# A change to a kernel

A Trainium2 kernel in raw Bass. Each change is traced through the code before it is run; then its result is given, and at the end why.

## The inputs

From the reference program:

~~~python
D_MODEL = 1024
BATCH = 1
SEQ = 256
DEPTH = 2
CHUNK = 64
N_MIXERS = 2
N_LAYERS_A = (DEPTH + 1) // 2
N_LAYERS_B = DEPTH // 2
A_HEADS = 8
A_HEAD_DIM = 64
A_V_DIM = 2 * A_HEAD_DIM
Q_BLOCK = 128
T5_BUCKETS = 32
T5_MAX_DIST = 1024
B_HEADS = 16
B_HEAD_DIM = D_MODEL // B_HEADS
LEFT_CHUNKS = 8
BAND = (LEFT_CHUNKS + 1) * CHUNK
MAX_REL = 256
N_EXPERTS = 16
N_GROUPS = 4
E_PER_GROUP = N_EXPERTS // N_GROUPS
TOPK_GROUPS = 1
TOP_K = 2
D_FF_EXPERT = 512
NORM_EPS = 1e-6
NEG_INF = -1e30
DEPTH_2 = 1
GRID_W = 64
CTX_LEN = 256
HEAD_DIM = 64
EPS = 1e-6
A_WIDTH = D_MODEL // 4
A_HEADS_2 = A_WIDTH // HEAD_DIM
A_CHUNK = 128
B_WIDTH = D_MODEL // 2
B_HEADS_2 = B_WIDTH // HEAD_DIM
B_KV_HEADS = 2
B_GROUP = B_HEADS_2 // B_KV_HEADS
B_KV_WIDTH = B_KV_HEADS * HEAD_DIM
ROPE_AXIS_DIM = HEAD_DIM // 2
ROPE_BASE = 10000.0
C_WIDTH = D_MODEL // 4
C_HEADS = C_WIDTH // HEAD_DIM
C_CHUNK = 64
MIX_WIDTH = A_WIDTH + B_WIDTH + C_WIDTH
OFF_B = 2 * A_WIDTH
OFF_KV = OFF_B + B_WIDTH
def setup_inputs(seed=0):
    out = dict(first_inputs(seed))
    for name, value in second_inputs(seed + 1).items():
        if name != "x":
            out[name + "_2"] = value
    return out
def setup_inputs(seed=0):
    import zlib
    import numpy as np
    out = dict(_drawn_inputs(seed))
    spreads = {}
    factors = {'norm_mix_g': 4.008,
     'a_q_gain': 5.161,
     'a_k_gain': 3.963,
     'a_subln_g': 2.673,
     'b_q_gain': 8.0,
     'b_k_gain': 8.0,
     'b_rel_bias': 4.716,
     'ctx_2': 4.488,
     'b_mod_2': 3.204,
     'norm1_w_2': 8.0,
     'b_s_2': 8.0,
     'q_norm_w_2': 8.0,
     'k_norm_w_2': 8.0,
     'hgrn_norm_w_2': 8.0,
     'norm2_w_2': 4.99,
     'b_grp_2': 7.396,
     'b_exp_2': 45.439}
    for name, (base, spread) in spreads.items():
        noise = np.random.default_rng([zlib.crc32(name.encode()), seed]).standard_normal(out[name].shape)
        drawn = base * np.exp(spread * noise) if base else spread * noise
        out[name] = __import__('jax').numpy.asarray(drawn.astype(out[name].dtype))
    for name, factor in factors.items():
        out[name] = (out[name] * factor).astype(out[name].dtype)
    return out
~~~

## The kernel

This version passes the check below. Parts that the changes do not touch are left out, as marked.

~~~python
from contextlib import ExitStack
import math
import numpy as np
# ... lines 4 to 9 stand in the diff
ACT = mybir.ActivationFunctionType
AX = mybir.AxisListType
P = 128
D = 1024
KT = D // P
S = 256
TT = S // P
FF = 512
FT = FF // P
CHUNK = 512
NSLOT = 6
SLOTS = 64
ROUNDS = S // SLOTS
# ... lines 23 to 32 left out
EXPERTS = (16, 16, 32)
# ... lines 34 to 39 left out
N_VEC = V_GAIN + 8
C_ID, C_ONE, C_PICK = 0, 128, 256
# ... lines 42 to 97 left out
def make_turn():
    at = {}
    def turn(sem, n=1):
        at[sem.name] = at.get(sem.name, 0) + n
        return at[sem.name]
    return turn
def program(nc, x, c, ada_w, ada_b, norm_mix_g, norm_ffn_g, t5_bias, a_w_qkv, a_q_gain, a_k_gain, a_lambda,
# ... lines 105 to 108 left out
    with ExitStack() as ctx:
        def sb(name, shape, dt=F32):
            return ctx.enter_context(nc.sbuf_tensor(name, shape, dt))
        def sem(name):
            return ctx.enter_context(nc.semaphore(name))
        ring = [sb(f"ring{s}", [P, KT * CHUNK]) for s in range(NSLOT)]
        xT = sb("xT", [P, KT, S])
        hh = sb("hh", [P, KT, 2 * S])
        sq = sb("sq", [P, KT * S])
# ... lines 118 to 128 left out
        rt, rstd = sb("rt", [P, S]), sb("rstd", [P, S])
        rw, rb = sb("rw", [P, KT, 16]), sb("rb", [P, 16])
        rw2, rb2 = sb("rw2", [P, KT, 36]), sb("rb2", [P, 36])
        eps, spare = sb("eps", [P, 1]), sb("spare", [1, 1])
# ... lines 133 to 139 stand in the diff
            v = arena[:, at:at + n]
            if len(shape) == 2:
                v = v.rearrange("p (a b) -> p a b", a=shape[0])
            elif len(shape) == 3:
                v = v.rearrange("p (a b c) -> p a b c", a=shape[0], b=shape[1])
            elif len(shape) == 4:
                v = v.rearrange("p (a b c d) -> p a b c d", a=shape[0], b=shape[1], c=shape[2])
            return v
# ... lines 148 to 157 left out
        s_sb = view(10240, 3, 2, P + S)
        probT = [view(12544 + 1024 * n, 2, 2, S) for n in range(2)]
        h_tok = view(0, TT, D)
        x_sel = view(2048, KT, 2 * SLOTS)
# ... lines 162 to 171 stand in the diff
        ws = view(9348, 4, P)
        bs = arena[0:1, 9860:10372]
        cT = view(10372, KT, S)
        uT, vm = view(0, 2, S), view(512, TT, S)
# ... lines 176 to 192 left out
        shift_row = arena[:, 12544:13056]
        rstd_tok = stat[:, 3, 0:TT]
        LK = z
# ... lines 196 to 201 stand in the diff
            return K(C_SEL + 30 - 2 * n, 32)
        ident, ones = K(C_ID), K(C_ONE)
# ... lines 204 to 210 left out
        scaled_router = [modrow[:, P:P + KT * (n + 1)].rearrange("p (k e) -> p k e", k=KT) for n in WIDTH]
        router_ps = [b[7][0:1, P:P + 16], b[7][0:1, P:P + 16], b[5][0:1, 0:36]]
# ... lines 213 to 220 stand in the diff
        table_in, out_done = sem("table_in"), sem("out_done")
        full = [sem(f"slot_full{s}") for s in range(NSLOT)]
        dve_step, act_step = sem("dve_step"), sem("act_step")
        turned, vec_step, csil_ready = sem("turned"), sem("vec_step"), sem("csil_ready")
        row_ps, row_ready, col_ready = sem("row_ps"), sem("row_ready"), sem("col_ready")
        x_ready, mod_rows, modrow_ready = sem("x_ready"), sem("mod_rows"), sem("modrow_ready")
        mod_cols, mod_ready = sem("mod_cols"), sem("mod_ready")
        sq_ready, ssq_ps, rt_ready, h_ready = sem("sq_ready"), sem("ssq_ps"), sem("rt_ready"), sem("h_ready")
        xn_ready = sem("xn_ready")
        rs_ready, bc_ps, norm_ready = (sem(n) for n in ("rs_ready", "bc_ps", "norm_ready"))
        proj_ps, evac = sem("proj_ps"), sem("evac")
        o_sums, o_rt, o_rs = sem("o_sums"), sem("o_rt"), sem("o_rs")
        scores_ps, s_added, max_ready, exp_ready, prob_ready = (sem(n) for n in ("scores_ps", "s_added", "max_ready", "exp_ready", "prob_ready"))
        turn_ps, probT_ready, pv_ps, o_ready = (sem(n) for n in ("turn_ps", "probT_ready", "pv_ps", "o_ready"))
        out_proj, x_half, x_attn = sem("out_proj"), sem("x_half"), sem("x_attn")
        logits_ps, h_turned, h_tok_ready = sem("logits_ps"), sem("h_turned"), sem("h_tok_ready")
        score_ready, mask_ready, rank_ps, n_ready = (sem(n) for n in ("score_ready", "mask_ready", "rank_ps", "n_ready"))
        in_proj, in_ready = sem("in_proj"), sem("in_ready")
        vm_ready, mix_ps, ymix_ready = sem("vm_ready"), sem("mix_ps"), sem("ymix_ready")
        prod_ready, sc_ps, sc_ready, dm_ready = (sem(n) for n in ("prod_ready", "sc_ps", "sc_ready", "dm_ready"))
        keys_turned, key_tok_ready, pool_step = sem("keys_turned"), sem("key_tok_ready"), sem("pool_step")
        update_ps, state_ready = sem("update_ps"), sem("state_ready")
        out_ps, dmT_ready, zero_ready, qq_exp = sem("out_ps"), sem("dmT_ready"), sem("zero_ready"), sem("qq_exp")
        arg_ready, prod_exp = sem("arg_ready"), sem("prod_exp")
        gap_ready, gap_exp = sem("gap_ready"), sem("gap_exp")
# ... lines 246 to 258 stand in the diff
        QKV, W_O = (a_w_qkv[0], b_w_qkv[0], w_in_2[0]), (a_w_o[0], b_w_o[0], w_out_2[0])
        GATE_W = (moe_w_gate[0], moe_w_gate[1], w1_2[0])
        UP_W = (moe_w_up[0], moe_w_up[1], w3_2[0])
        DOWN_W = (moe_w_down[0], moe_w_down[1], w2_2[0])
# ... lines 263 to 314 left out
        def moe_slot(l, a, m):
            return (moe_at[l] + 2 * m + a) % NSLOT
# ... lines 317 to 342 left out
        const(rw2[:, :, 0:GROUPS], w_grp_2[0].rearrange("(k p) e -> p k e", p=P))
        const(rw2[:, :, GROUPS:36], w_exp_2[0].rearrange("(k p) e -> p k e", p=P))
# ... lines 345 to 350 stand in the diff
            sp.dma_start(cst[:, 0:N_EARLY], cst_d[:, 0:N_EARLY]).then_inc(x_in, 16)
            for dst, src in cond_loads:
                sp.dma_start(dst, src).then_inc(x_in, 16)
            sp.dma_start(sq[:, :].rearrange("p (t d) -> p t d", t=TT),
                         x[0].rearrange("(t p) d -> p t d", p=P)).then_inc(x_in, 16)
            def load(n):
                src, _, _ = chunks[n]
                if n >= NSLOT and n - NSLOT not in fenced:
                    _, used, value = chunks[n - NSLOT]
                    sp.wait_ge(used, value)
                k = src.shape[1]
                s = slot_of_chunk(n)
# ... lines 363 to 382 stand in the diff
                sp.dma_start(ws, w_s_2[0].rearrange("h t s -> t h s")).then_inc(table_in, 16)
                sp.dma_start(bs, b_s_2.rearrange("a h t -> a (h t)")).then_inc(table_in, 16)
            def experts(l):
                E, M = EXPERTS[l], MOE[l]
                for m in range(3):
                    if l == 1 and m == 1:
                        load_hybrid()
                    for a in range(2):
                        n = moe_at[l] + 2 * m + a - NSLOT
                        _, used, value = chunks[n]
# ... lines 393 to 413 stand in the diff
            for n in range(6):
                load(n)
            sp.dma_start(cst[:, N_EARLY:N_CST], cst_d[:, N_EARLY:N_CST]).then_inc(table_in, 16)
            for n in range(6, 11):
                load(n)
            sp.wait_ge(t5_row, turn(t5_row))
            sp.dma_start(t5_dram, t5row).then_inc(t5_out, 16)
            sp.wait_ge(t5_out, 16)
            sp.dma_start(bias[:, 0:8, :], bass.AP(t5_dram.tensor, 0, [[1, P], [512, 8], [1, S]])).then_inc(bias_in, 16)
            for n in range(11, 18):
                load(n)
            for dst, src in const_loads:
                sp.dma_start(dst, src, allow_slow_non_contiguous=True).then_inc(const_in, 16)
# ... lines 427 to 430 left out
            sp.wait_ge(MOE[0]["added"], more_rounds[0] * (EXPERTS[0] // 2 * 4) + (EXPERTS[0] // 2 * 4 + 2))
            sp.dma_start(bias[:, :, :], bass.AP(b_rel_bias.tensor, 1, [[1, P], [513, 16], [1, S]])).then_inc(bias_in, 16)
# ... lines 433 to 436 left out
            sp.wait_ge(arg_ready, 2 * SUB)
            load(out_at[2][0])
            sp.wait_ge(out_ps, 1)
            load(out_at[2][1])
            experts(2)
            for t in range(TT):
                sp.wait_ge(out_tok, 2 * (t + 1))
# ... lines 444 to 452 stand in the diff
            return slice(m * HEAD, (m + 1) * HEAD)
        def mod_window(g):
# ... lines 455 to 462 left out
        def mod_products(g):
            n = PRODUCTS.get(g, KT)
            parts = [(k, k % 4) for k in range(n)]
            return parts if n == KT else parts + [(n, g % 4 if n == 0 else 3)]
        def quarter_ends(batch, last):
            seen = {}
            for g in (reversed(batch) if last else batch):
                for k, q in (reversed(mod_products(g)) if last else mod_products(g)):
                    seen.setdefault(q, (g, k))
# ... lines 472 to 477 stand in the diff
        nlk = slot[:, 4 * (S + 1):4 * (S + 1) + 8 * S].rearrange("p (h a b t) -> p h a b t", h=2, a=2, b=2)
        lks = nlk[:, 0]
        state = ring[slot_of_chunk(out_at[2][1])][:, :].rearrange("p (d h j v) -> p d h j v", d=2, h=2, j=NSUB)
# ... lines 481 to 519 left out
        def _(pe):
            turn = make_turn()
            mm = nc.tensor.matmul
            def chunk_in(n):
                s = slot_of_chunk(n)
                pe.wait_ge(full[s], 16 * (n // NSLOT + 1))
# ... lines 526 to 605 left out
            def attention_layer(l):
# ... lines 607 to 612 left out
                def project(i, n):
                    bank_free(i)
                    w = chunk_in(at[n])
                    s4 = (i - 2, i - 6, 0, i - 11, i - 15)[(i >= 6) + (i >= 10) + (i >= 11) + (i >= 15)]
                    for k in range(KT):
                        if i == 2:
                            pe.wait_ge(h_ready, turn(h_ready))
                        last = mm(b[i % 2][:, 0:S], w[:, k, cols(s4)], hh[:, k, 0:S], start=(k == 0), stop=(k == KT - 1))
                    last.then_inc(proj_ps, 1)
# ... lines 622 to 627 left out
                def sums(i):
# ... lines 629 to 634 left out
                def spread(v, group):
# ... lines 636 to 824 left out
            def route(l):
                E = EXPERTS[l]
# ... lines 827 to 845 left out
                mm(b[7][:, E:2 * E], ones, mask[:, 0, :], start=False, stop=True).then_inc(rank_ps, 1)
                affine_by_row(l)
                for t in range(TT):
                    last = mm(b[4][:, 0:E], ones, mask[:, t, :], start=(t == 0), stop=(t == TT - 1))
# ... lines 850 to 935 stand in the diff
                        last = nc.tensor.transpose(b[first + k // 2][:, cols(k % 2 * TT + t)], src(t, k), ident)
                    if k % 2 == 1:
                        last.then_inc(last_sem, 1)
            def hybrid():
                x0, x1 = b[4], b[5]
                def part(o, n, mms, first=0, last_k=KT):
# ... lines 942 to 1018 left out
                def steps(i):
# ... lines 1020 to 1279 left out
            rest = N_VEC - P
# ... lines 1281 to 1322 left out
        def _(act):
# ... lines 1324 to 1330 left out
            def shift(at, by):
                for k in range(KT):
                    act.wait_ge(xn_ready, turn(xn_ready))
                    fn(hh[:, k, at:at + S], sq[:, k * S:(k + 1) * S], ACT.Identity, bias=by[:, k:k + 1],
                       scale=1.0).then_inc(h_ready, 1)
# ... lines 1336 to 1365 left out
            def attention_layer(l):
                base, heads = 22 * l, 8 * l
                maps = 1 if l == 0 else 2
                def queries(i, h):
                    act.wait_ge(proj_ps, base + i + 1)
                    src = blocks(b[i % 2][:, 0:S])
# ... lines 1372 to 1410 left out
                def out_root(group):
                    act.wait_ge(o_sums, group + 1)
                    fn(rt_o[:, :], b[6][:, 0:S], ACT.Sqrt, bias=eps[:, :], scale=1.0 / P).then_inc(o_rt, 1)
                for t in range(TT):
                    first_value_copy(t)
                for i in range(4):
                    queries(2 + i, i)
                    if l == 0 and i == 0:
                        act.wait_ge(vec_ps, 4)
                        fn(t5row, b[5][0:8, :], ACT.Copy).then_inc(t5_row, 1)
# ... lines 1421 to 1463 left out
                mods_copy(2 * l + 3)
            def route(l):
# ... lines 1466 to 1485 stand in the diff
                    for k in range(4):
                        last = fn(x_sel[:, k, :], b[0][:, cols(k)], ACT.Identity, bias=affine_rows[:, 1, k:k + 1],
                                  scale=affine_rows[:, 0, k:k + 1])
                    last.then_inc(M["sel_a"], 1)
                act.wait_ge(col_ready, AFFINE_ROWS[l])
                act.wait_ge(M["gathered"], 1)
                first()
                act.wait_ge(n_ready, l + 1)
                m = act.value_load(nit[0:1, 0:1], min_val=1, max_val=ROUNDS * EXPERTS[l] // 2 - 1)
# ... lines 1495 to 1512 stand in the diff
                act.wait_ge(M["added"], m * 4 + 6)
            def hybrid():
                zz = z.rearrange("p a b t -> p (a b t)")
                def take(dst, src, idx, f=ACT.Copy):
                    act.wait_ge(in_proj, idx + 1)
                    fn(dst, src, f).then_inc(in_ready, 1)
                def decay_in(idx, at):
                    take(z[:, idx % 4 // 2, idx % 2, at:at + S], b[idx % 4][:, 0:S], idx)
                def query(j):
                    act.wait_ge(in_proj, 18 + j)
                    src = b[5 - j % 2][:, 0:S]
                    fn(q2[:, j, :], src, ACT.Copy)
                    fn(sq_q[:, j, :], src, ACT.Square).then_inc(in_ready, 1)
                def keys_doubled(g):
                    act.wait_ge(bc_ps, 47 + g)
                    fn(kd[:, g, :], b[4 + g], ACT.Copy).then_inc(in_ready, 1)
# ... lines 1529 to 1546 left out
                def heads_out(p_):
                    act.wait_ge(pv_ps, 16 + p_ + 1)
                    fn(ymix[:, 2 + p_, :], b[7][:, 0:S], ACT.Copy).then_inc(o_ready, 1)
                def turned_scores(w):
# ... lines 1551 to 1553 left out
                    fn(dmT[:, w % 2], b[(5, 4, 4, 5)[w]].rearrange("p (n t) -> p n t", n=4), ACT.Copy).then_inc(dmT_ready, 1)
# ... lines 1555 to 1564 left out
                fn(sq[:, :], zz, ACT.Abs).then_inc(act_step, 1)
# ... lines 1566 to 1698 left out
        def _(pool):
# ... lines 1700 to 1731 left out
        def _(dve):
            turn = make_turn()
            steps = [0]
            tt, ts, stt = nc.vector.tensor_tensor, nc.vector.tensor_scalar, nc.vector.scalar_tensor_tensor
            def then(ins):
                steps[0] += 1
                ins.then_inc(dve_step, 1)
                dve.wait_ge(dve_step, steps[0])
# ... lines 1740 to 1751 left out
            def mods_add(batch):
                dve.wait_ge(mod_cols, batch + 1)
                o = b[7][:, 0:P].rearrange("p (s j) -> p j s", s=4)
                part = lambda a: a.rearrange("p (n s) -> p n s", s=4)
# ... lines 1756 to 1758 left out
                def scale(dst, shifts, v):
# ... lines 1760 to 1828 left out
            def attention_layer(l):
# ... lines 1830 to 1938 left out
                for c in range(KT):
                    dve.wait_ge(out_proj, 16 * l + 8 + c + 1)
# ... lines 1941 to 1947 left out
            def choose(l, sel):
                E = EXPERTS[l]
# ... lines 1950 to 1957 left out
                chosen = r["index"][:, :, 0:2].rearrange("p t n -> p n t").unsqueeze(3).broadcast_to([P, 2, TT, E])
                then(tt(r["hots"], ie, chosen, ALU.is_equal))
                tt(route_mask(l), r["hot"][0], r["hot"][1], ALU.add).then_inc(mask_ready, 1)
# ... lines 1961 to 1975 stand in the diff
                turn(rt_ready)
                nc.vector.memset(r["masked"], NEG)
                nc.vector.memset(r["g8"], FAR)
# ... lines 1979 to 1986 stand in the diff
                    g = r["sel"].rearrange("p t (g e) -> p (t g) e", g=GROUPS)
                    s6 = r["sums"]
# ... lines 1989 to 1996 left out
                    gate = r["gate"]
                    then(tt(gate, mask, score, ALU.mult))
                    then(nc.vector.tensor_reduce(r["total"], gate, AX.X, ALU.add))
# ... lines 2000 to 2006 stand in the diff
                    then(last)
                    then(nc.vector.tensor_copy(r["g8"][:, :, 0:GROUPS], lg[:, :, 0:GROUPS]))
# ... lines 2009 to 2012 left out
                    tt(route_gap[:, :, 4:5], r["best"][:, :, 1:2], r["best"][:, :, 0:1], ALU.subtract).then_inc(gap_ready, 1)
# ... lines 2014 to 2020 left out
                    gate = r["gate"]
                    then(tt(gate, r["hot"][0], r["inv"].unsqueeze(2).broadcast_to([P, TT, E]), ALU.mult))
                    then(tt(r["hot"][1], r["hot"][1], r["inv1"].unsqueeze(2).broadcast_to([P, TT, E]), ALU.mult))
                    then(tt(gate, gate, r["hot"][1], ALU.add))
                dve.wait_ge(rank_ps, turn(rank_ps))
# ... lines 2026 to 2034 stand in the diff
                then(ts(r["steps"], K(C_IOTA + 1, ROUNDS - 1), float(SLOTS), None, ALU.mult))
# ... lines 2036 to 2041 stand in the diff
                for n in range(ROUNDS):
                    ts(slot_of[:, :, n * E:(n + 1) * E], r["masked"], -float(SLOTS) * n, None, ALU.add)
# ... lines 2044 to 2093 stand in the diff
                    pair_of(i, False)
                pair_of(m, True)
                if l == 0:
                    dve.wait_ge(M["added"], m * 4 + 6)
                if l == 1:
                    dve.wait_ge(M["added"], m * 4 + 6)
            def hybrid():
# ... lines 2101 to 2141 left out
                tt(qq, qq, qh.unsqueeze(1).broadcast_to([P, 2, 2, S]), ALU.mult).then_inc(decays_ready, 1)
# ... lines 2143 to 2332 left out
    for i, (shape, dtype) in enumerate(_OUTS):
# ... lines 2334 to 2337 left out
~~~

## The check

Each version is built for the chip and then run in the instruction-level simulator with its race detector on. The run must end, and the outputs must be finite and agree with the reference within bounds. A version can fail by a data race, a semaphore race, a deadlock, NaN or inf, wrong values, a read of memory that it has not written, or a refusal by the build. The simulator fills memory that was never written with NaN and refuses most reads of bytes that still belong to an earlier tile.

## Change 1, to the kernel above

~~~diff
--- before.py
+++ after.py
@@ -4,6 +4,7 @@
 import concourse.bass as bass
 from concourse import mybir
 F32 = mybir.dt.float32
+BF16 = mybir.dt.bfloat16
 I32 = mybir.dt.int32
 U32 = mybir.dt.uint32
 ALU = mybir.AluOpType
@@ -133,7 +134,7 @@
         nlam = sb("nlam", [P, 1])
         lift = sb("lift", [1, 37])
         stat = sb("stat", [P, 4, 12])
-        nit = sb("nit", [P, 2], I32)
+        nit = sb("nit", [P, 3], I32)
         arena = sb("arena", [P, 14592])
         def view(at, *shape):
             n = int(np.prod(shape))
@@ -162,10 +163,14 @@
         hid, hidT = view(3072, FF), view(3584, FT, 2 * SLOTS)
         gate_act = sq[:, 0:FF]
         y_sel = view(4096, D)
+        y_part = arena[:, 0:3 * D // 2].bitcast(BF16).rearrange("p (n d) -> p n d", n=3)
         pick = view(5120, TT, 2 * SLOTS)
-        pick_g = view(5376, TT, 2 * SLOTS)
-        spread_g = view(5632, S)
-        pick_n = view(5888, TT, 2 * SLOTS)
+        spread = arena[:, 5376:5504].bitcast(BF16)
+        pick_part = arena[:, 5504:5632].bitcast(BF16).rearrange("p (t s) -> p t s", t=TT)
+        gate_part = arena[:, 5632:6022].bitcast(BF16).rearrange("p (n t e) -> p n t e", n=3, t=TT)
+        gate_now = arena[:, 6024:6030].bitcast(BF16).rearrange("p (n t a) -> p n t a", n=3, t=TT)
+        gate_col = view(6032, 1)
+        ident_part = arena[:, 6040:6104].bitcast(BF16)
         slot_of, gate_of = view(6144, TT, 130), view(6404, TT, 130)
         r0 = 6664
         ctx_tok = view(7300, TT, D)
@@ -196,6 +201,13 @@
         lnb = sq[:, :].rearrange("p (a b c) -> p a b c", a=2, b=2)
         oT = hh[:, :, S:2 * S]
         ymix = hh[:, :, 0:S]
+        by_part = lambda a: a.bitcast(BF16).rearrange("p (n t k c) -> p n t k c", n=a.shape[1] // D, t=TT, c=P)
+        halves = ymix.bitcast(BF16).rearrange("p k (n c) -> p n k c", c=P)
+        lowest, top, lower = by_part(arena[:, 12420:13444]), by_part(sq[:, 512:1536]), by_part(arena[:, 12544:14592])
+        def tok_part(l, n, t):
+            if l == 1:
+                return lowest[:, 0, t] if n == 2 else halves[:, 2 * n + t]
+            return top[:, 0, t] if n == 0 else lower[:, n - 1, t]
         def K(at, n=P, rows=P):
             return cst[0:rows, at:at + n]
         def heads_to(n):
@@ -213,8 +225,8 @@
         eight_ids = y_sel
         affine_ps = b[4][:, S:S + P]
         TOKEN_ROOTS, ROUTER_ROW, SHIFT_ROWS = (1, 5), (3, 6, 7), (2, 4)
-        TOKEN_SCALE, ROUTER_SCALED, LOGIT_SCALE, SHIFT_COLS = (1, 6), (2, 7, 10), (3, 8), (None, 5)
-        EIGHT_READY, AFFINE_ROWS = (2, 7, 11), (4, 9, 12)
+        TOKEN_SCALE, ROUTER_SCALED, LOGIT_SCALE, SHIFT_COLS = (1, 6), (2, 7, 10), (3, 8, 12), (None, 5)
+        EIGHT_READY, AFFINE_ROWS = (2, 7, 11), (4, 9, 13)
         t5_dram = nc.dram_tensor("t5_rows", (8, 512), F32, kind="Internal").ap()
         vec_in, const_in, x_in = sem("vec_in"), sem("const_in"), sem("x_in")
         t5_row, t5_out, bias_in = sem("t5_row"), sem("t5_out"), sem("bias_in")
@@ -246,13 +258,14 @@
         vec_ps, vm_sums, vm_rt = sem("vec_ps"), sem("vm_sums"), sem("vm_rt")
         dm_ps, ln_ready, log_ready, decays_ready = sem("dm_ps"), sem("ln_ready"), sem("log_ready"), sem("decays_ready")
         out_tok = sem("out_tok")
+        top_ready, parts_ready = sem("top_ready"), sem("parts_ready")
         MOE = []
         for l in range(3):
             MOE.append({n: sem(f"{n}_{l}") for n in (
-                "pick_ready", "pickg_ready", "gathered", "sel_a", "sel_b", "gate_ps", "silu_ready", "up_ps",
-                "hid_ready", "turned_ps", "hidT_ready", "down_ps", "y_a", "y_b", "comb_ps", "added")})
-            MOE[l]["done"] = ((MOE[l]["gate_ps"], 2), (MOE[l]["up_ps"], 2), (MOE[l]["down_ps"], 3))
-            MOE[l]["full"] = [[sem(f"{n}_full{h}_{l}") for h in range(2)] for n in ("gate", "up", "down")]
+                "pick_ready", "gathered", "sel_a", "sel_b", "gate_ps", "gate_ready", "spread_ps", "up_ps",
+                "hid_ready", "hid_turned", "hidT_ready", "down_ps", "y_top", "y_rest", "comb_ps", "added")})
+            MOE[l]["done"] = (MOE[l]["gate_ps"], MOE[l]["up_ps"], MOE[l]["down_ps"])
+            MOE[l]["full"] = [[sem(f"{n}_full{h}_{l}") for h in range(parts)] for n, parts in (("gate", 1), ("up", 1), ("down", 1))]
         def columns(w, n):
             return w[:, n * CHUNK:(n + 1) * CHUNK].rearrange("(k p) n -> p k n", p=P)
         MOD_W = (ada_w[0], ada_w[1], w_mod_2[0])
@@ -345,6 +358,15 @@
         const(rb2[:, 0:GROUPS], b_grp_2[0].partition_broadcast(P))
         const(rb2[:, GROUPS:36], b_exp_2[0].partition_broadcast(P))
         block = ctx.enter_context(nc.Block())
+        R8 = [ring[s][:, :].rearrange("p (k n) -> p k n", k=KT) for s in range(NSLOT)]
+        R4 = [ring[s][:, :].rearrange("p (k n) -> p k n", k=FT) for s in range(NSLOT)]
+        spare_slots = (view(8448, KT, CHUNK), hh[:, :, :])
+        DOWN_STEPS = 2
+        def expert_slot(l, a, m, is_odd):
+            s = moe_slot(l, a, m)
+            if m == 0 and l != 1 and is_odd:
+                return spare_slots[a]
+            return (R4 if m == 2 else R8)[s]
         @block.sync
         def _(sp):
             turn = make_turn()
@@ -363,20 +385,38 @@
                 sp.dma_start(ring[s][:, :].rearrange("p (k n) -> p k n", k=k), src).then_inc(full[s], 16)
             fenced = set()
             more_rounds = [None] * 3
-            def expert(l, a, m, e, h):
-                s = moe_slot(l, a, m)
-                w = (GATE_W, UP_W, DOWN_W)[m][l]
-                n = (FT if m == 2 else KT) // 2
-                src = w[bass.ds(e, 1)].rearrange("a (p k) n -> p (a k) n", p=P)
-                dst = ring[s][:, :].rearrange("p (k n) -> p k n", k=2 * n)
-                sp.dma_start(dst[:, h * n:(h + 1) * n, :], src[:, h * n:(h + 1) * n, :]).then_inc(MOE[l]["full"][m][h], 16)
-            def pair_loads(l, i, before):
-                for m in range(3):
-                    done, steps = MOE[l]["done"][m]
-                    for h in range(2):
-                        sp.wait_ge(done, before * steps - (steps - 1 if h == 0 else 0))
-                        for a in range(2):
-                            expert(l, a, m, 2 * i + a, h)
+            def expert(l, a, m, i, is_odd):
+                dst = expert_slot(l, a, m, is_odd)
+                n = (FT if m == 2 else KT)
+                src = (GATE_W, UP_W, DOWN_W)[m][l][bass.ds(2 * i + a, 1)].rearrange("a (p k) n -> p (a k) n", p=P)
+                parts = MOE[l]["full"][m]
+                n //= len(parts)
+                for h, part in enumerate(parts):
+                    sp.dma_start(dst[:, h * n:(h + 1) * n, :], src[:, h * n:(h + 1) * n, :]).then_inc(part, 16)
+            def both(l, m, i, is_odd=0):
+                for a in range(2):
+                    expert(l, a, m, i, is_odd)
+            def following(l, i, is_odd, gates):
+                gate, up, down = MOE[l]["done"]
+                if gates and l != 1:
+                    sp.wait_ge(gate, i + 1)
+                    both(l, 0, i + 2, is_odd)
+                if l == 1:
+                    sp.wait_ge(gate, i + 1)
+                    both(l, 0, i + 1)
+                sp.wait_ge(up, i + 1)
+                both(l, 1, i + 1)
+                sp.wait_ge(down, DOWN_STEPS * i + DOWN_STEPS)
+                both(l, 2, i + 1)
+            def further(l, r, i, is_odd):
+                gate, up, down = MOE[l]["done"]
+                at = r * (EXPERTS[l] // 2) + i + EXPERTS[l] // 2
+                sp.wait_ge(gate, at if l == 1 else at - 1)
+                both(l, 0, i, is_odd)
+                sp.wait_ge(up, at)
+                both(l, 1, i)
+                sp.wait_ge(down, DOWN_STEPS * at)
+                both(l, 2, i)
             def load_hybrid():
                 sp.wait_ge(s_added, 16)
                 sp.dma_start(ctx_tok, ctx_2[0].rearrange("(t p) d -> p t d", p=P)).then_inc(table_in, 16)
@@ -393,21 +433,28 @@
                         sp.wait_ge(used, value)
                         if l == 2 and m + a == 0:
                             sp.wait_ge(update_ps, 4)
-                        for h in range(2):
-                            expert(l, a, m, a, h)
-                with sp.Fori(1, E // 2) as i:
-                    pair_loads(l, i, i)
+                        expert(l, a, m, 0, 0)
+                if l != 1:
+                    sp.wait_ge(out_proj, 16 * l + 16)
+                    both(l, 0, 1, 1)
+                with sp.Fori(0, E // 4 - 1) as j:
+                    following(l, 2 * j, 0, True)
+                    following(l, 2 * j + 1, 1, True)
+                following(l, E // 2 - 2, 0, False)
                 sp.wait_ge(n_ready, turn(n_ready))
                 more = sp.value_load(nit[0:1, 1:2], min_val=0, max_val=ROUNDS - 1)
                 with sp.If(more > 0):
                     with sp.Fori(0, more) as r:
-                        with sp.Fori(0, E // 2) as i:
-                            pair_loads(l, i, r * (E // 2) + i + E // 2)
+                        with sp.Fori(0, E // 4) as j:
+                            further(l, r, 2 * j, 0)
+                            further(l, r, 2 * j + 1, 1)
                 more_rounds[l] = more
             def after_experts(l, n, loads):
                 for k in range(NSLOT):
-                    done, steps = MOE[l]["done"][k // 2]
-                    sp.wait_ge(done, more_rounds[l] * (EXPERTS[l] // 2 * steps) + EXPERTS[l] // 2 * steps)
+                    steps = (1, 1, DOWN_STEPS)[k // 2]
+                    early = 1 if k < 2 and l != 1 else 0
+                    sp.wait_ge(MOE[l]["done"][k // 2],
+                               more_rounds[l] * (EXPERTS[l] // 2 * steps) + (EXPERTS[l] // 2 * steps - early))
                     fenced.add(n + k - NSLOT)
                     if k < loads:
                         load(n + k)
@@ -444,9 +491,7 @@
                 sp.dma_start(out[0, t * P:(t + 1) * P, :], sq[:, t * D:(t + 1) * D]).then_inc(out_done, 16)
             sp.wait_ge(out_done, 16 * TT)
         score2_pair = lambda u: pair[0 if u == 0 else (u - 1) % 2]
-        sums = (b[7], b[4], b[3], b[7])
-        R8 = [ring[s][:, :].rearrange("p (k n) -> p k n", k=KT) for s in range(NSLOT)]
-        R4 = [ring[s][:, :].rearrange("p (k n) -> p k n", k=FT) for s in range(NSLOT)]
+        sums, sums_last = (b[7], b[4], b[0], b[1]), (b[7], b[4], b[3], b[2])
         def cols(t):
             return slice(t * P, (t + 1) * P)
         def half(m):
@@ -472,6 +517,7 @@
             return set(seen.values())
         reverse = lambda a: a.rearrange("p (t i) -> p t i", t=TT)[:, :, ::-1]
         blocks = lambda a: a.rearrange("p (t i) -> p t i", t=TT)
+        by_block = lambda a: a.rearrange("p (k c) -> p k c", c=P)
         at_q = lambda qt: slice(0, P) if qt == 0 else slice(P, P + S)
         slot = ring[slot_of_chunk(in_at)]
         bpad = slot[:, 0:4 * (S + 1)].rearrange("p (a b t) -> p a b t", a=2, b=2)
@@ -850,86 +896,103 @@
                 last.then_inc(rank_ps, 1)
             def experts(l):
                 M = MOE[l]
+                def gather_first(part):
+                    for k in range(4 * part, 4 * part + 4):
+                        for t in range(TT):
+                            last = mm(b[part][:, cols(k % 4)], h_tok[:, t, cols(k)], pick[:, t, :],
+                                      start=(t == 0), stop=(t == TT - 1))
+                    last.then_inc(M["gathered"], 1)
                 def gather(part):
                     for k in range(4 * part, 4 * part + 4):
-                        for t in range(TT):
-                            last = mm(b[part][:, cols(k % 4)], h_tok[:, t, cols(k)], pick_n[:, t, :],
-                                      start=(t == 0), stop=(t == TT - 1))
+                        for n in range(3):
+                            for t in range(TT):
+                                last = mm(b[part][:, cols(k % 4)], tok_part(l, n, t)[:, k, :], pick_part[:, t, :],
+                                          start=(n + t == 0), stop=(n == 2 and t == TT - 1))
                     last.then_inc(M["gathered"], 1)
-                def project(i, m):
+                def project(i, m, is_odd=0):
                     for k in range(KT):
-                        if k % 4 == 0:
-                            pe.wait_ge(M["full"][m][k // 4], 32 * i + 32)
-                        if m == 1 and k == 0:
-                            pe.wait_ge(M["added"], 4 * i + 1)
+                        if k == 0:
+                            pe.wait_ge(M["full"][m][0], 32 * i + 32)
+                        if m == 0 and k == 0:
+                            pe.wait_ge(M["sel_a"], i + 1)
                         if m == 0 and k == 4:
                             pe.wait_ge(M["sel_b"], i + 1)
                         for a in range(2):
-                            last = mm(b[2 + m][half(a), :], x_sel[:, k, half(a)], R8[moe_slot(l, a, m)][:, k, :],
+                            last = mm(b[2 + m][half(a), :], x_sel[:, k, half(a)], expert_slot(l, a, m, is_odd)[:, k, :],
                                       start=(k == 0), stop=(k == KT - 1))
-                        if k % 4 == 3:
-                            last.then_inc(M["up_ps" if m else "gate_ps"], 1)
+                    last.then_inc(M["up_ps" if m else "gate_ps"], 1)
+                def spread_out(i):
+                    pe.wait_ge(M["pick_ready"], 2 * i + 3)
+                    for t in range(TT):
+                        mm(b[6][:, cols(t)], pick_part[:, t, :], ident_part, start=True, stop=True)
+                    for t in range(TT):
+                        for n in range(3):
+                            for a in range(2):
+                                last = mm(b[6][half(a), S:S + 1], pick_part[:, t, half(a)], gate_now[:, n, t, a:a + 1],
+                                          start=(n + t == 0), stop=(n == 2 and t == TT - 1))
+                    last.then_inc(M["spread_ps"], 1)
                 def down(i):
-                    for h in range(2):
-                        pe.wait_ge(M["full"][2][h], 32 * i + 32)
-                        for n in range(2):
-                            for f in (2 * h, 2 * h + 1):
-                                for a in range(2):
-                                    last = mm(b[5 + n][half(a), :], hidT[:, f, half(a)],
-                                              R4[moe_slot(l, a, 2)][:, f, n * 512:(n + 1) * 512],
-                                              start=(f == 0), stop=(f == FT - 1))
-                            if h + n >= 1:
-                                last.then_inc(M["down_ps"], 1)
+                    pe.wait_ge(M["full"][2][0], 32 * i + 32)
+                    for n in range(2):
+                        for f in range(FT):
+                            for a in range(2):
+                                last = mm(b[5 + n][half(a), :], hidT[:, f, half(a)],
+                                          R4[moe_slot(l, a, 2)][:, f, n * 512:(n + 1) * 512],
+                                          start=(f == 0), stop=(f == FT - 1))
+                        last.then_inc(M["down_ps"], 1)
+                def combine(i, banks):
+                    pe.wait_ge(M["added"], 4 * i + 2)
+                    for r in range(4):
+                        if r % 2 == 0:
+                            pe.wait_ge(M["y_rest"], 4 * i + 2 + r)
+                        for k in range(2):
+                            for n in range(3):
+                                last = mm(banks[r][:, k * S:(k + 1) * S], y_part[:, n, cols(2 * r + k)], spread,
+                                          start=(n == 0), stop=(n == 2))
+                        last.then_inc(M["comb_ps"], 1)
                 pe.wait_ge(h_tok_ready, turn(h_tok_ready, 4))
-                pe.wait_ge(M["pick_ready"], 2)
-                gather(0)
-                gather(1)
+                pe.wait_ge(M["pick_ready"], 1)
+                gather_first(0)
+                gather_first(1)
                 pe.wait_ge(n_ready, l + 1)
                 if l == 1:
                     summed_squares(28)
-                m = pe.value_load(nit[0:1, 0:1], min_val=1, max_val=ROUNDS * EXPERTS[l] // 2 - 1)
-                def pair_of(i, last_pair):
-                    pe.wait_ge(M["sel_a"], i + 1)
-                    project(i, 0)
+                m = pe.value_load(nit[0:1, 2:3], min_val=1, max_val=ROUNDS * EXPERTS[l] // 4 - 1)
+                project(0, 0)
+                spread_out(0)
+                def pair_of(i, is_odd, last_pair):
                     project(i, 1)
-                    pe.wait_ge(M["pickg_ready"], i + 1)
-                    pe.wait_ge(M["silu_ready"], i + 1)
-                    for t in range(TT):
-                        last = nc.tensor.transpose(b[2][:, cols(t)], pick_g[:, t, :], ident)
-                    last.then_inc(M["turned_ps"], 1)
+                    pe.wait_ge(M["added"], 4 * i + 1)
                     if not last_pair:
                         pe.wait_ge(M["pick_ready"], 2 * i + 4)
+                        pe.wait_ge(parts_ready, TT * l + TT)
                         gather(0)
                     pe.wait_ge(M["hid_ready"], i + 1)
-                    pe.wait_ge(M["added"], 4 * i + 2)
                     for f in range(FT):
                         last = nc.tensor.transpose(b[4][:, cols(f)], hid[:, cols(f)], ident)
-                    last.then_inc(M["turned_ps"], 1)
+                    last.then_inc(M["hid_turned"], 1)
                     if not last_pair:
+                        pe.wait_ge(M["added"], 4 * i + 2)
                         gather(1)
                     pe.wait_ge(M["hidT_ready"], i + 1)
                     down(i)
-                    pe.wait_ge(M["y_a"], i + 1)
-                    for r in range(4):
-                        if r == 2:
-                            pe.wait_ge(M["y_b"], i + 1)
-                        if r == 0:
-                            pe.wait_ge(M["added"], 4 * i + 2)
-                        if r == 3:
-                            pe.wait_ge(M["added"], 4 * i + 3)
-                        for k in range(2):
-                            last = mm(sums[r][:, k * S:(k + 1) * S], y_sel[:, cols(2 * r + k)], spread_g,
-                                      start=True, stop=True)
-                        last.then_inc(M["comb_ps"], 1)
-                with pe.Fori(0, m) as i:
-                    pair_of(i, False)
-                pair_of(m, True)
+                    if last_pair:
+                        combine(i, sums_last)
+                    else:
+                        project(i + 1, 0, 1 - is_odd)
+                        combine(i, sums)
+                        spread_out(i + 1)
+                with pe.Fori(0, m) as j:
+                    pair_of(2 * j, 0, False)
+                    pair_of(2 * j + 1, 1, False)
+                pair_of(2 * m, 0, False)
+                pair_of(2 * m + 1, 1, True)
                 if l == 1:
                     pe.wait_ge(h_ready, turn(h_ready, KT))
                     decay_part(0, S)
                 if l == 0:
                     shift_rows(1)
-                pe.wait_ge(M["added"], m * 4 + 6)
+                pe.wait_ge(M["added"], m * 8 + 10)
             def turn_tokens(src, last_sem, first=1):
                 for k in range(KT):
                     for t in range(TT):
@@ -1466,20 +1529,24 @@
                 if l < 2:
                     fn(spare[0:1, 0:1], eps[0:1, 0:1], ACT.Sigmoid)
                 act.wait_ge(logits_ps, turn(logits_ps))
+                act.wait_ge(col_ready, LOGIT_SCALE[l])
                 if l < 2:
-                    act.wait_ge(col_ready, LOGIT_SCALE[l])
                     for t in range(TT):
                         last = fn(route_score(l)[:, t, :], b[5 + t][:, 0:16], ACT.Sigmoid, scale=rstd_tok[:, t:t + 1])
                     last.then_inc(score_ready, 1)
                 for n in range(4):
                     act.wait_ge(h_turned, turn(h_turned))
                     by_row = h_tok[:, n // 2, :].rearrange("p (k q) -> p q k", k=KT)[:, n % 2 * 64:(n % 2 + 1) * 64, :]
-                    fn(by_row, b[n].rearrange("p (q k) -> p q k", k=KT), ACT.Copy).then_inc(h_tok_ready, 1)
+                    fn(by_row, b[n].rearrange("p (q k) -> p q k", k=KT), ACT.Identity,
+                       scale=rstd_tok[:, n // 2:n // 2 + 1]).then_inc(h_tok_ready, 1)
                 if l == 1:
                     context_squares()
                 if l == 2:
                     act.wait_ge(gap_ready, 1)
                     fn(route_gap_exp, route_gap, ACT.Exp).then_inc(gap_exp, 1)
+                act.wait_ge(h_tok_ready, 4 * l + 4)
+                for t in range(TT):
+                    fn(tok_part(l, 0, t), by_block(h_tok[:, t, :]), ACT.Copy).then_inc(top_ready, 1)
             def experts(l):
                 M = MOE[l]
                 def first():
@@ -1495,18 +1562,27 @@
                 if l == 1:
                     context_norm()
                     act.wait_ge(h_ready, 3 * KT)
+                def gate_out(i):
+                    act.wait_ge(M["gate_ps"], i + 1)
+                    fn(gate_act, b[2], ACT.Silu).then_inc(M["gate_ready"], 1)
+                    act.wait_ge(M["spread_ps"], i + 1)
+                    fn(spread, b[6][:, 0:S], ACT.Copy)
+                    fn(gate_col, b[6][:, S:S + 1], ACT.Copy).then_inc(M["gate_ready"], 1)
                 def pair_of(i, last_pair):
-                    act.wait_ge(M["gate_ps"], 2 * i + 2)
-                    fn(gate_act, b[2], ACT.Silu).then_inc(M["silu_ready"], 1)
-                    act.wait_ge(M["turned_ps"], 2 * i + 1)
-                    fn(spread_g, b[2][:, 0:S], ACT.Copy)
+                    act.wait_ge(M["hid_turned"], i + 1)
+                    fn(hidT, b[4].rearrange("p (f s) -> p f s", f=FT), ACT.Copy).then_inc(M["hidT_ready"], 1)
                     if not last_pair:
                         act.wait_ge(M["gathered"], 2 * i + 3)
                         first()
-                    act.wait_ge(M["turned_ps"], 2 * i + 2)
-                    fn(hidT, b[4].rearrange("p (f s) -> p f s", f=FT), ACT.Copy).then_inc(M["hidT_ready"], 1)
-                    act.wait_ge(M["down_ps"], 3 * i + 2)
-                    fn(y_sel[:, 0:512], b[5], ACT.Copy).then_inc(M["y_a"], 1)
+                    for n in range(2):
+                        act.wait_ge(M["down_ps"], 2 * i + 1 + n)
+                        fn(y_part[:, 0, n * 512:(n + 1) * 512], b[5 + n], ACT.Copy).then_inc(M["y_top"], 1)
+                        act.wait_ge(M["y_rest"], 4 * i + 2 * n + 1)
+                        fn(y_part[:, 1, n * 512:(n + 1) * 512], y_sel[:, n * 512:(n + 1) * 512],
+                           ACT.Copy).then_inc(M["y_top"], 1)
+                    if not last_pair:
+                        gate_out(i + 1)
+                gate_out(0)
                 with act.Fori(0, m) as i:
                     pair_of(i, False)
                 pair_of(m, True)
@@ -1961,15 +2037,11 @@
                 dve.wait_ge(mask_ready, turn(mask_ready))
             iota = K(C_IOTA + 1, SLOTS).unsqueeze(1).unsqueeze(1).broadcast_to([P, TT, 2, SLOTS])
             as4 = lambda a: a.rearrange("p t (a s) -> p t a s", a=2)
-            def expert_pick(l, slots):
-                tt(as4(pick), iota, slots.unsqueeze(3).broadcast_to([P, TT, 2, SLOTS]),
+            def expert_pick(l, slots, dst):
+                tt(as4(dst), iota, slots.unsqueeze(3).broadcast_to([P, TT, 2, SLOTS]),
                    ALU.is_equal).then_inc(MOE[l]["pick_ready"], 1)
-            def expert_pick_normed(l):
-                tt(pick_n, pick, rstd_tok.unsqueeze(2).broadcast_to([P, TT, 2 * SLOTS]),
-                   ALU.mult).then_inc(MOE[l]["pick_ready"], 1)
             def expert_gate(l, at):
-                tt(as4(pick_g), as4(pick), gate_of[:, :, at].unsqueeze(3).broadcast_to([P, TT, 2, SLOTS]),
-                   ALU.mult).then_inc(MOE[l]["pickg_ready"], 1)
+                nc.vector.tensor_copy(gate_now, gate_part[:, :, :, at]).then_inc(MOE[l]["pick_ready"], 1)
             def route(l):
                 E, M = EXPERTS[l], MOE[l]
                 r = route_work(l)
@@ -1979,8 +2051,8 @@
                 dve.wait_ge(logits_ps, l + 1)
                 for t in range(TT):
                     last = nc.vector.reciprocal(rstd_tok[:, t:t + 1], b[5 + t][:, WIDTH[l]:WIDTH[l] + 1])
+                last.then_inc(col_ready, 1)
                 if l < 2:
-                    last.then_inc(col_ready, 1)
                     dve.wait_ge(score_ready, turn(score_ready))
                     score = route_score(l)
                     then(tt(r["sel"], score, rb[:, :].unsqueeze(1).broadcast_to([P, TT, 16]), ALU.add))
@@ -2000,7 +2072,7 @@
                     then(nc.vector.reciprocal(r["inv"], r["total"]))
                     then(tt(gate, gate, r["inv"].unsqueeze(2).broadcast_to([P, TT, E]), ALU.mult))
                 else:
-                    then(last)
+                    dve.wait_ge(col_ready, LOGIT_SCALE[l])
                     lg = r["logits"]
                     for t in range(TT):
                         last = stt(lg[:, t, :], b[5 + t][:, 0:36], rstd_tok[:, t:t + 1], rb2[:, :], ALU.mult, ALU.add)
@@ -2026,9 +2098,7 @@
                 last = ROUNDS * E
                 then(stt(r["masked"], b[7][:, 0:TT * E].rearrange("p (t e) -> p t e", t=TT), 1.0, route_mask(l),
                          ALU.add, ALU.mult))
-                expert_pick(l, r["masked"][:, :, 0:2])
-                dve.wait_ge(M["pick_ready"], 1)
-                expert_pick_normed(l)
+                expert_pick(l, r["masked"][:, :, 0:2], pick)
                 dve.wait_ge(rank_ps, turn(rank_ps))
                 affine_take()
                 then(nc.vector.tensor_reduce(r["most"], b[4][:, 0:E], AX.X, ALU.max))
@@ -2036,6 +2106,7 @@
                 then(ts(r["steps"], r["steps"], r["most"], None, ALU.is_lt))
                 then(nc.vector.tensor_reduce(r["most"], r["steps"], AX.X, ALU.add))
                 then(nc.vector.tensor_copy(nit[:, 1:2], r["most"]))
+                then(ts(nit[:, 2:3], r["most"], E / 4.0, E / 4.0 - 1.0, ALU.mult, ALU.add))
                 ts(nit[:, 0:1], r["most"], E / 2.0, E / 2.0 - 1.0, ALU.mult, ALU.add).then_inc(n_ready, 1)
                 nc.vector.memset(slot_of[:, :, last:last + 2], -1.0)
                 nc.vector.memset(gate_of[:, :, last:last + 2], 0.0).then_inc(M["added"], 2)
@@ -2044,50 +2115,58 @@
                     then(nc.vector.tensor_copy(gate_of[:, :, n * E:(n + 1) * E], gate))
             def experts(l):
                 M = MOE[l]
-                pick_pair = lambda at: expert_pick(l, slot_of[:, :, at])
-                gate_pair = lambda at: expert_gate(l, at)
                 dve.wait_ge(n_ready, l + 1)
                 m = dve.value_load(nit[0:1, 0:1], min_val=1, max_val=ROUNDS * EXPERTS[l] // 2 - 1)
-                dve.wait_ge(M["pick_ready"], 1)
-                gate_pair(slice(0, 2))
                 dve.wait_ge(col_ready, AFFINE_ROWS[l])
                 def second():
                     for k in range(4):
                         last = ts(x_sel[:, 4 + k, :], b[1][:, cols(k)], affine_rows[:, 0, 4 + k:5 + k],
                                   affine_rows[:, 1, 4 + k:5 + k], ALU.mult, ALU.add)
-                    return last
+                    last.then_inc(M["sel_b"], 1)
                 dve.wait_ge(M["gathered"], 2)
-                second().then_inc(M["sel_b"], 1)
+                second()
+                nc.vector.tensor_copy(ident_part, ident)
+                nc.vector.tensor_copy(pick_part, pick).then_inc(M["pick_ready"], 1)
+                then(nc.vector.tensor_copy(gate_part[:, 0], gate_of))
+                then(tt(gate_of, gate_of, gate_part[:, 0], ALU.subtract))
+                then(nc.vector.tensor_copy(gate_part[:, 1], gate_of))
+                then(tt(gate_part[:, 2], gate_of, gate_part[:, 1], ALU.subtract))
+                expert_gate(l, slice(0, 2))
                 if l == 0:
                     then(nc.vector.memset(shift_cols, 0.0))
                     nc.vector.tensor_copy(shift_cols[:, :, 0], mod[:, 1, SH1:SH1 + KT]).then_inc(col_ready, 1)
                 if l == 1:
                     norm(cT, gainc)
+                for t in range(TT):
+                    rest = by_block(h_tok[:, t, :])
+                    dve.wait_ge(top_ready, TT * l + t + 1)
+                    then(tt(rest, rest, tok_part(l, 0, t), ALU.subtract))
+                    then(nc.vector.tensor_copy(tok_part(l, 1, t), rest))
+                    tt(tok_part(l, 2, t), rest, tok_part(l, 1, t), ALU.subtract).then_inc(parts_ready, 1)
                 def pair_of(i, last_pair):
                     if not last_pair:
                         nxt = bass.ds(2 * i + 2, 2)
-                        dve.wait_ge(M["gathered"], 2 * i + 2)
-                        dve.wait_ge(M["pickg_ready"], i + 1)
-                        pick_pair(nxt)
-                        dve.wait_ge(M["pick_ready"], 2 * i + 3)
-                        expert_pick_normed(l)
-                    dve.wait_ge(M["silu_ready"], i + 1)
-                    dve.wait_ge(M["up_ps"], 2 * i + 2)
+                        dve.wait_ge(M["spread_ps"], i + 1)
+                        expert_pick(l, slot_of[:, :, nxt], pick_part)
+                        expert_gate(l, nxt)
+                    dve.wait_ge(M["gate_ready"], 2 * i + 2)
+                    dve.wait_ge(M["up_ps"], i + 1)
                     by_row = lambda a: a.rearrange("p (q f) -> p q f", f=FT)
-                    tt(hid.rearrange("p (f q) -> p q f", f=FT), by_row(gate_act), by_row(b[3]),
-                       ALU.mult).then_inc(M["hid_ready"], 1)
-                    dve.wait_ge(M["turned_ps"], 2 * i + 1)
+                    stt(hid.rearrange("p (f q) -> p q f", f=FT), by_row(gate_act), gate_col, by_row(b[3]),
+                        ALU.mult, ALU.mult).then_inc(M["hid_ready"], 1)
                     if not last_pair:
-                        dve.wait_ge(M["pick_ready"], 2 * i + 4)
-                        gate_pair(nxt)
                         dve.wait_ge(M["gathered"], 2 * i + 4)
-                        second().then_inc(M["sel_b"], 1)
-                    dve.wait_ge(M["down_ps"], 3 * i + 3)
-                    nc.vector.tensor_copy(y_sel[:, 512:1024], b[6]).then_inc(M["y_b"], 1)
+                        second()
+                    for n in range(2):
+                        at = slice(n * 512, (n + 1) * 512)
+                        dve.wait_ge(M["y_top"], 4 * i + 2 * n + 1)
+                        tt(y_sel[:, at], b[5 + n], y_part[:, 0, at], ALU.subtract).then_inc(M["y_rest"], 1)
+                        dve.wait_ge(M["y_top"], 4 * i + 2 * n + 2)
+                        tt(y_part[:, 2, at], y_sel[:, at], y_part[:, 1, at], ALU.subtract).then_inc(M["y_rest"], 1)
                     for r in range(4):
                         dve.wait_ge(M["comb_ps"], 4 * i + r + 1)
                         for k in range(2 * r, 2 * r + 2):
-                            last = stt(xT[:, k, :], sums[r][:, k % 2 * S:(k % 2 + 1) * S],
+                            last = stt(xT[:, k, :], (sums_last if last_pair else sums)[r][:, k % 2 * S:(k % 2 + 1) * S],
                                        mod[:, l, G2 + k:G2 + k + 1], xT[:, k, :], ALU.mult, ALU.add)
                         last.then_inc(M["added"], 1)
                 with dve.Fori(0, m) as i:
~~~

### Trace

1. Hunks in order.
 - `nit` grows to 3 columns.
 - New bf16 views: `y_part` 0:1536, `spread` 5376:5504, `pick_part` 5504:5632, `gate_part` 5632:6022, `gate_now` 6024:6030, `gate_col` 6032, `ident_part` 6040:6104.
 - `tok_part` lies in `sq`, the arena from 12420/12544, or `ymix`.
 - `LOGIT_SCALE` and `AFFINE_ROWS` shift; `top_ready`, `parts_ready` and new MOE semaphores appear.
 - `full` has one semaphore per matrix.
 - `spare_slots` are arena 8448:12544 and `hh`.
 - SP: `expert`, `both`, `following`, `further`, `after_experts`.
 - `sums` is banks 7,4,0,1; `sums_last` is 7,4,3,2.
 - PE, ACT and DVE expert loops are rebuilt; `h_tok` is scaled on ACT.

2. Shapes. `gate_part` is 390 words, 780 bf16, and 3*2*130 = 780. `gate_now` is 12 bf16 for 3*2*2. `lower` is 4096 bf16 = 2*2*8*128. `lowest` begins at 12420, where `cT` (10372+2048) ends. The spare slot ends at 12544, where `lower` begins. `slot_of` at 6144 is clear of `ident_part`. No overlap among these.

3. `y_part` covers `h_tok` 0:2048. Could ACT write it while DVE still splits `h_tok`? ACT waits `down_ps`. Pair 0 is never the last, so PE passes `parts_ready` at TT*l+TT before `down(0)`. DVE's in-place subtract follows `gathered` 2, so `gather_first` has finished reading.

4. Trip counts. E=16, most=0: DVE and ACT run m=7 plus one, 8 pairs. PE has 16/4-1=3, so 2*3+2=8 pairs. `added` ends at 2+32=34, and m*8+10=34. `nit[:, 2:3]` is written through `then` before `n_ready`.

5. `pick_ready`: 1 in route, 2 for the `pick_part` copy, 3 for `expert_gate`. `spread_out(0)` waits 3. In pair i the counts are 2i+4 and 2i+5; `gather(0)` waits 2i+4 and `spread_out(i+1)` waits 2i+5. DVE overwrites `pick_part` after `spread_ps` i+1, which PE posts after its gathers for pair i.

6. Banks. Combine r=2 writes bank 0, which holds pair i+1's gather; `project(i + 1, 0, ...)` first waits `sel_a` i+2 and `sel_b` i+2. Next `gather(0)` waits `added` 4i+1, the r=2 take of pair i-1 (from 4i-2: 4i-1, 4i, 4i+1). `gather(1)` waits 4i+2, the r=3 take. Bank 6: `down(i)` follows `hid_ready`, which follows `gate_ready` 2i+2, after both ACT copies. `spread_out(i+1)` follows `y_rest` 4i+4. For pairs after the first these hold. At l=1 `spread_out(0)` comes after `summed_squares(28)`; the bank it writes stands in omitted lines, so nothing is concluded.

7. `y_top`/`y_rest` at i=0: ACT posts y_top 1; DVE posts y_rest 1; ACT waits y_rest 1 and posts y_top 2; DVE waits 2 and posts y_rest 2. Then 3, 3, 4, 4. PE waits y_rest 2 and 4. No cycle. The DVE subtract has one PSUM input, as is allowed.

8. Accumulation in `spread_out`: transposed blocks fill 0:256, each alone, then column S starts at n+t==0 for each half. The Trainium skill's page "PSUM — Partial Sum Buffer" states that a first matmul clears bits, not data, for its bank and quadrants; the finished blocks stay and the halves occupy different quadrants. bf16 operands match in every new product. Three bf16 parts keep the fp32 value closely.

9. `col_ready` in layer 2: 10, 11, then the new 12 by the reciprocal, then 13. ACT waits 12 before scaling `h_tok`; `AFFINE_ROWS` is 13. Consistent.

10. Loads, slots first. For l=0 pair 0's gates go to ring slots, pair 1's to `spare_slots`. `following(i)` waits `gate` i+1 and loads pair i+2 into pair i's buffer. `further` waits at-1, enough for a buffer last used by pair at-2. The buffers are protected against overwriting.

11. Loads, semaphores. How many gate loads may be in flight on `full[0][0]`? The constructor now reads `("gate", 1), ("up", 1), ("down", 1)`, so even and odd buffers share one. SP does `expert(l, a, m, 0, 0)` for the first gates, +32, then
 `sp.wait_ge(out_proj, 16 * l + 16)` and `both(l, 0, 1, 1)`, another +32.
 Nothing printed between them waits for the first 32. PE waits `pe.wait_ge(M["full"][m][0], 32 * i + 32)`, so 32 at i=0. The order "pair 0 landed before pair 1 was issued" comes only from time.

12. Can a later trip close it? In `following(0)`, `gate` 1 proves that PE finished project(0,0), so pair 0's wait was passed. It says nothing about pair 1, whose load may still be in flight when `both(l, 0, 2, 0)` is issued. PE's wait for pair 1 is 64. Suppose pair 1 has given 20 of its 32 and pair 2 has given 12: 32+20+12=64 passes with part of pair 1 absent. Middle trip i=3: `gate` 4 releases pair 5 while pair 4 may be in flight; PE's wait for pair 4 is 160, and before it PE waits for pair 3's up load, issued behind pair 4's gates.

13. Does one issuing queue order them? The skill's "DMA: Bandwidth & Descriptors" states that completion is not FIFO per issuing engine, and that two DMAs in flight on one semaphore can pass the count of the first early; it asks for one semaphore per in-flight slot. The two `a` halves of one pair are safe, since the wait asks for their sum. Pairs 0 and 1, or 1 and 2, are not. The removed `pair_loads` waited for the gate work of the preceding pair before each gate load, so PE had already passed the earlier threshold.

14. Up and down loads: `following` waits `up` i+1 before pair i+1, so no two pairs share flight. Layer 1 gates wait `gate` i+1 before pair i+1, likewise. Only l=0 and l=2 gates are exposed.

15. Remaining: `out_proj` 48 in layer 2 and the extent of `route_work` beyond 6664 depend on omitted lines. `after_experts` subtracts 1 for the ring gate slots, right because the last pair uses the spare.

16. Weighing. Arithmetic, banks and handshakes close. The gate prefetch is left: the wait at 32*i+32 on `full[0][0]` can be met by increments of the next pair's DMAs, already in layer 0 at its first pairs. The same hole leaves PE's weight read unordered with its DMA, but the shared count is the cause and is expected to be met first. The forecast is a semaphore race.

Verdict before the run: it fails with a semaphore race (chance of passing: 22 in 100).

### Result

The version failed with a semaphore race.

~~~text
SemaphoreRace: PE (I-1627) waits for semaphore $207 gate_full0_0 >= 32, which can be met by SP (I-120) (incremented it to 16), SP (I-122) (incremented it to 32) and also by SP (I-132) (incremented it to 48), SP (I-133) (incremented it to 64): on hardware the wait may pass after either.
~~~

## Trying a fix

Steps 11 and 12 found this: PE's `gate_full0_0 >= 32` counts I-120 and I-122, pair 0's gates, while I-132 and I-133, pair 1's, reach 64 unordered. Each of the two gate buffers needs its own semaphore and count in layers 0 and 2.

~~~diff
--- before.py
+++ after.py
@@ -266,5 +266,5 @@
                 "hid_ready", "hid_turned", "hidT_ready", "down_ps", "y_top", "y_rest", "comb_ps", "added")})
             MOE[l]["done"] = (MOE[l]["gate_ps"], MOE[l]["up_ps"], MOE[l]["down_ps"])
-            MOE[l]["full"] = [[sem(f"{n}_full{h}_{l}") for h in range(parts)] for n, parts in (("gate", 1), ("up", 1), ("down", 1))]
+            MOE[l]["full"] = [[sem(f"{n}_full{h}_{l}") for h in range(parts)] for n, parts in (("gate", 2), ("up", 1), ("down", 1))]
         def columns(w, n):
             return w[:, n * CHUNK:(n + 1) * CHUNK].rearrange("(k p) n -> p k n", p=P)
@@ -391,4 +391,6 @@
                 src = (GATE_W, UP_W, DOWN_W)[m][l][bass.ds(2 * i + a, 1)].rearrange("a (p k) n -> p (a k) n", p=P)
                 parts = MOE[l]["full"][m]
+                if m == 0:
+                    parts = [parts[0 if l == 1 else is_odd]]
                 n //= len(parts)
                 for h, part in enumerate(parts):
@@ -913,5 +915,8 @@
                     for k in range(KT):
                         if k == 0:
-                            pe.wait_ge(M["full"][m][0], 32 * i + 32)
+                            if m == 0 and l != 1:
+                                pe.wait_ge(M["full"][0][is_odd], 16 * i + 32 - 16 * is_odd)
+                            else:
+                                pe.wait_ge(M["full"][m][0], 32 * i + 32)
                         if m == 0 and k == 0:
                             pe.wait_ge(M["sel_a"], i + 1)
~~~

Pair i waits 16*i+32 on the even semaphore or 16*i+16 on the odd one. Pair i+2 increments that semaphore only after `gate` i+1, hence after PE's wait. `further` keeps the parity because E/2 is even, and layer 1 keeps one count. Three semaphores are added, still fewer than before the change. The main risk is a fault the first one hid, likely where the spare buffers or token parts meet data of left-out lines. Chance of passing: 66 in 100.

The patched version passed the check.

The run confirms that a gate semaphore per parity in layers 0 and 2 removes the race and that no other fault shows in the simulator; the patched version was not run on a chip. The patch cures the fault and keeps the prefetch. It adds no wait and gives up no overlap, only semaphores, of which layer 1's second is never used. Layer 2 and the later rounds were not tested alone.

## Why change 1 failed

The deciding rule is on the Trainium skill's page "DMA: Bandwidth & Descriptors": completion is not FIFO per issuing engine, and two DMAs in flight on one semaphore can meet a count early. In the passing kernel, `pair_loads` waited for gate work of the preceding pair first, so PE had passed the earlier threshold. By that page a chip could multiply weights that have not landed; this was not run.

The trace in hindsight. Steps 11 to 13 decided it; their 32, 64 and 160 recount correctly.

Step 1 is false in listing `gate_col` among the new bf16 views: `view(6032, 1)` has no bitcast and is fp32.

Step 2 is false in "No overlap among these": `lowest` is 12420:13444 and the spare slot is 8448:12544, so they share 124 words. They are kept apart by layer, since `lowest` serves only `l == 1` and the spare slot only `l != 1`. The step also misses that `lowest` shares 12544:13444 with `lower`, which serves only `l != 1`, and that `cT` at 10372:12420 lies inside the spare slot.

Step 3 is false in "`y_part` covers `h_tok` 0:2048": it covers 0:1536.

Steps 6 and 15 left the bank of `summed_squares(28)`, the `out_proj` count of 48 in layer 2 and the extent of `route_work` open. The patched version keeps those lines and passes, which settles them for the simulator only. No second fault was named beyond the weight read, which the patch orders too.

To carry over. When loads are prefetched one buffer further ahead, check for each load whether it is issued after the consumer has provably passed the previous threshold on that same semaphore, or after the increments which that threshold counts have provably arrived. Either order is enough; protecting the buffer from overwriting does not protect the count.
